# A change to a kernel

A Trainium2 kernel in raw Bass. Each change is traced through the code before it is run; then its result is given, and at the end why.

## The inputs

From the reference program:

~~~python
D_MODEL = 2048
BATCH = 1
SEQ = 256
DEPTH = 1
HEAD_DIM = 128
NSA_HEADS = 8
NSA_KV_HEADS = 2
NSA_GROUP = NSA_HEADS // NSA_KV_HEADS
CMP_BLOCK = 32
CMP_STRIDE = 16
SEL_BLOCK = 64
N_SEL = 16
WINDOW = 512
SEL_QUERY_BLOCK = 64
FORCE_BONUS = 1e4
DSA_HEADS = 8
KV_LATENT = 256
IDX_HEADS = 4
IDX_DIM = 64
DSA_TOPK_MAX = 256
QUERY_BLOCK = 128
GMLP_GROUPS = 8
GMLP_GROUP_DIM = 128
GMLP_WIDTH = GMLP_GROUPS * GMLP_GROUP_DIM
GMLP_CHUNK = 128
N_BRANCHES = 3
BRANCH_WIDTH = D_MODEL // 2
KV_COLS = NSA_KV_HEADS * HEAD_DIM
IN_SPLITS = (NSA_HEADS * HEAD_DIM,
             KV_COLS, KV_COLS,
             KV_COLS, KV_COLS,
             KV_COLS, KV_COLS,
             NSA_HEADS * 3,
             DSA_HEADS * HEAD_DIM,
             KV_LATENT,
             IDX_HEADS * IDX_DIM,
             IDX_DIM,
             IDX_HEADS,
             2 * GMLP_WIDTH,
             N_BRANCHES * D_MODEL)
IN_COLS = sum(IN_SPLITS)
N_GROUPS = 4
EXPERTS_PER_GROUP = 4
~~~

The reference program's inputs, by name, type and shape:

~~~text
x: float32 [1, 256, 2048]
w_in: float32 [1, 2048, 12380]
cmp_w1: float32 [1, 2, 4096, 128]
cmp_w2: float32 [1, 2, 128, 128]
cmp_pe: float32 [1, 2, 32, 128]
w_uk: float32 [1, 8, 256, 128]
w_uv: float32 [1, 8, 256, 128]
kv_norm_g: float32 [1, 256]
gmlp_ln_g: float32 [1, 1024]
gmlp_ln_b: float32 [1, 1024]
gmlp_w_s: float32 [1, 8, 128, 128]
gmlp_b_s: float32 [1, 8, 128]
w_branch: float32 [1, 3, 1024, 2048]
w_out: float32 [1, 2048, 2048]
ln1_g: float32 [1, 2048]
ln1_b: float32 [1, 2048]
router_group_w: float32 [1, 2048, 4]
router_group_b: float32 [1, 4]
router_expert_w: float32 [1, 2048, 16]
router_expert_b: float32 [1, 16]
expert_w_gate: float32 [1, 16, 2048, 512]
expert_w_up: float32 [1, 16, 2048, 512]
expert_w_down: float32 [1, 16, 512, 2048]
ln2_g: float32 [1, 2048]
ln2_b: float32 [1, 2048]
~~~

## The kernel

This version passes the check below. Parts that the changes do not touch are left out, as marked.

~~~python
from contextlib import ExitStack, contextmanager
import numpy as np
import concourse.bass as bass
from concourse import mybir
F32, F32R, I32 = mybir.dt.float32, mybir.dt.float32r, mybir.dt.int32
ALU, ACT, AX = mybir.AluOpType, mybir.ActivationFunctionType, mybir.AxisListType
P = 128
D = 2048
S = 256
T = S // P
KT = D // P
HEADS, KV, HD = 8, 2, 128
GROUP = HEADS // KV
CMP, STRIDE = 32, 16
NC = (S - CMP) // STRIDE + 1
LAT = 256
IH, ID = 4, 64
TOPK = min(256, S // 4)
GG = 8
W = 1024
NB = 3
NG, EG = 4, 4
NE = NG * EG
DE = 512
SLOTS = 64
PASSES = -(-S // SLOTS)
PAIRS = NE // 2
RC = 32
MRAW = 16
MU = 24
ALPHA = 2 ** 0.25
EPS = 1e-5
NEG = -1e30
TAKEN = -3e38
C_QA, C_KC, C_KS, C_KW, C_GN = 0, 1024, 1536, 2048, 2560
C_QB, C_CKV, C_QI, C_KI, C_UV, C_GM = 2584, 3608, 3864, 4120, 4188, 6236
LB = 4
NKI = ID + IH
NGN = HEADS * 3
NSM = NKI + NGN
UNIT = 2048
RAW, SPLIT = 6, 2
QUADS = KT // 4
class Chain:
    def __init__(self, eng, sem):
        self.eng, self.sem, self.n, self.off = eng, sem, 0, 0
    def link(self, ins):
        self.n += 1
        ins.then_inc(self.sem, 1)
        self.eng.wait_ge(self.sem, self.off + self.n)
    @contextmanager
    def loop(self, count, per):
        with self.eng.Fori(0, count) as i:
            n0, off0 = self.n, self.off
            self.off = off0 + i * per
            yield i
            assert self.n - n0 == per, (self.n - n0, per)
            self.off = off0
        self.n = n0 + per * count
def build(nc, A, out):
    offset = [1152]
    made = {}
    def at(name, off, shape, dt=F32):
        return nc.alloc_sbuf_tensor_at(name, shape, dt, offset=off)
    def sb(name, shape, dt=F32):
        size = -(-int(np.prod(shape[1:])) * 4 // 32) * 32
        off = offset[0]
        offset[0] += size
        assert offset[0] <= 229344, (name, offset[0])
        made[name] = off
        return at(name, off, shape, dt)
    with ExitStack() as ctx:
        def sem(name):
            return ctx.enter_context(nc.semaphore(name))
        w_in = A["w_in"][0]
        units = []
        def chunk_units(c0):
            for q in range(QUADS):
                src = w_in[q * 512:(q + 1) * 512, c0:c0 + 512].rearrange("(k p) n -> p k n", p=P)
                units.append((src, 4, 512))
        units.append((w_in[:, C_KI:C_KI + NKI].rearrange("(k p) n -> p k n", p=P), KT, NSM))
        chunks = {"small": (0, 0)}
        def chunk(name, c0):
            chunks[name] = (len(chunks), len(units))
            chunk_units(c0)
# ... lines 86 to 103 left out
        NCH = len(chunks)
        UB = QUADS + 2
        BR = [2, 0, 1]
        U1 = U0 + NB * 4 * UB
        assert UB % RAW == 0 and UB % SPLIT == 0
        def last(name):
            return chunks[name][1] + QUADS - 1
# ... lines 111 to 123 left out
        ident = sb("ident", [P, P])
# ... lines 125 to 143 left out
        bst, bag = sb("bst", [P, T, 4, 6]), sb("bag", [P, T, 2])
# ... lines 145 to 148 left out
        XP = CMP * KV * NC
# ... lines 150 to 176 left out
        mhi, mlo = at("mhi", O2, [P, KT, S], F32R), at("mlo", made["qaT"], [P, KT, S], F32R)
        xr = at("xr", made["xlo"], [P, T, D])
# ... lines 179 to 182 left out
        xT = at("xT", made["sig"], [P, 4, S])
# ... lines 184 to 191 left out
        def carve(which, name, shape, dt=F32):
            off = small[which]
            small[which] += -(-int(np.prod(shape[1:])) * 4 // 32) * 32
            return at(name, off, shape, dt)
# ... lines 196 to 198 left out
        wsl, lgT = carve(0, "wsl", [P, S], F32R), carve(0, "lgT", [P, S])
        assert small[0] <= made["ksT"] + 8192
        before, ones = carve(1, "before", [P, P]), carve(1, "ones", [P, P])
        iota64, iota4 = carve(1, "iota64", [P, SLOTS]), carve(1, "iota4", [P, NG])
        wr, br = carve(1, "wr", [P, KT, RC]), carve(1, "br", [P, NG + NE])
# ... lines 204 to 208 left out
        sel, comb, pos = (carve(1, n, [P, T, NE]) for n in ("sel", "comb", "pos"))
        cnt, runs = carve(1, "cnt", [P, PASSES]), carve(1, "runs", [P, 4], I32)
        warm, tot = carve(1, "warm", [P, 4]), carve(1, "tot", [P, T, NE])
        fold = carve(1, "fold", [P, NG + NE])
# ... lines 213 to 218 left out
        main = [ctx.enter_context(nc.psum_tensor(f"main{j}", [P, 2, 512], F32)) for j in range(2)]
        att = ctx.enter_context(nc.psum_tensor("att", [P, 4, 512], F32))
        def sems(names):
            return (sem(n) for n in names.split())
        landed = [sem(f"landed{j}") for j in range(RAW)]
        hi_done, lo_done, unit_used = sems("hi_done lo_done unit_used")
        chunk_out = sem("chunk_out")
        step_free = sem("step_free")
        pch, ach, dch = sems("pch ach dch")
# ... lines 228 to 236 left out
        p_ps, p_out, o_ps, o_hi, att_free = sems("p_ps p_out o_ps o_hi att_free")
        uk_in = [sem(f"uk_in{j}") for j in range(4)]
        kv_ps, kh_out, vh_out = sems("kv_ps kh_out vh_out")
        m_ps, m_hi, m_lo, xr_in, out_free = sems("m_ps m_hi m_lo xr_in out_free")
        l1_in, l1_var, l1_std, l1_mul, z_ok, acc_ok, gb_in, gb_ps, gb_out = sems(
            "l1_in l1_var l1_std l1_mul z_ok acc_ok gb_in gb_ps gb_out")
        wr_in, br_in, gw_ok, gs_ok, gs_ps, t_ps, t_out, lt_ps, lt_out, r_ps = sems(
            "wr_in br_in gw_ok gs_ok gs_ps t_ps t_out lt_ps lt_out r_ps")
        moe_const, sel_ok, eg_in, eg_out, ed_in, ed_out, pos_ps, np_ok = sems(
            "moe_const sel_ok eg_in eg_out ed_in ed_out pos_ps np_ok")
        mlanded = [sem(f"mlanded{j}") for j in range(MRAW)]
        m_used, hot_ok, cmb_ok, xg_ps, xg_out, ws_t, wsl_out = sems("m_used hot_ok cmb_ok xg_ps xg_out ws_t wsl_out")
        silu_ok, h_ok, ht_ps, ht_out, y_ps, y_out, sc_ps, sc_free, y_hi, y_lo = sems("silu_ok h_ok ht_ps ht_out y_ps y_out sc_ps sc_free y_hi y_lo")
        l2_in, l2_var, l2_std, l2_mul, z2_ok, centred, out_ok, out_ok_p, out_done = sems(
            "l2_in l2_var l2_std l2_mul z2_ok centred out_ok out_ok_p out_done")
        def view(tensor, slot, k, n):
            return tensor[:, slot, 0:k * n].rearrange("p (k n) -> p k n", n=n)
        def expert_unit(r, pair):
            e = pair * 2 + r % 2
            if r < 4 * QUADS:
                q, name = r // 4, ("expert_w_gate", "expert_w_up")[r % 4 // 2]
                rows = A[name][0, bass.ds(e, 1), q * 512:(q + 1) * 512, :]
                return rows.rearrange("a (p k) f -> p a (k f)", p=P)
            kf = (r - 4 * QUADS) // 2
            return A["expert_w_down"][0, bass.ds(e, 1), kf * P:(kf + 1) * P, :].rearrange("a p d -> p a d")
        blocks = [(n // 4, slice(n % 4 * 512, (n % 4 + 1) * 512)) for n in range(4 * T)]
        POOL_OUT, DVE_OUT = blocks[:3], blocks[3:]
        def moe_loads(sp):
            def load(r, pair, turn):
                slot = r % MRAW
                if turn is not None:
                    sp.wait_ge(m_used, turn)
                dst = mraw[slot][:].unsqueeze(1)
                sp.dma_start(dst, expert_unit(r % MU, pair)).then_inc(mlanded[slot], 16)
            def pair_of(m, r, ahead=0):
                return (m * 2 + r // MU + 2 * ahead + (PAIRS if r % MU >= 4 * QUADS else 0)) % PAIRS
            sp.wait_ge(unit_used, U1)
            for r in range(MRAW):
                if 4 <= r < 4 + RAW:
                    sp.wait_ge(lo_done, U1 + 11 + r - 4)
                if r == 4 + RAW:
                    sp.wait_ge(unit_used, U1 + 4 * QUADS)
                load(r, r // MU, None)
            sp.wait_ge(np_ok, 3)
            more = sp.value_load(runs[0:1, 2:3], min_val=PAIRS // 2 - 1, max_val=PAIRS // 2 * PASSES - 1)
            with sp.Fori(0, more) as m:
# ... lines 283 to 286 left out
            for r in range(MRAW, 2 * MU):
                load(r, PAIRS - 2 + r // MU, more * (2 * MU) + r - MRAW + 1)
            sp.wait_ge(acc_ok, 1)
            sp.dma_start(l2g[:], A["ln2_g"].to_broadcast([P, D])).then_inc(l2_in, 16)
            sp.dma_start(l2b[:], A["ln2_b"].to_broadcast([P, D])).then_inc(l2_in, 16)
        def moe_pe(pe, residual_T, route):
            residual_T(3)
            route(3)
            pe.wait_ge(lt_out, 1)
            for t in range(T):
                ins = pe.matmul(main[0][:, 1, t * 32:t * 32 + NG + NE], lgT[:, t * P:(t + 1) * P], fold[:],
                                start=(t == 0), stop=True, skip_group_check=True)
            ins.then_inc(r_ps, 1)
            pe.wait_ge(sel_ok, 1)
            pe.wait_ge(moe_const, 2)
            r_ = main[1][:, 0, :]
            flat = sel[:].rearrange("p t e -> p (t e)")
            pe.matmul(r_[:, 0:T * NE], before[:], flat, start=True, stop=True, skip_group_check=True)
            pe.matmul(r_[:, T * NE:2 * T * NE], ones[:], flat, start=False, stop=True,
                      skip_group_check=True).then_inc(pos_ps, 1)
            pe.wait_ge(np_ok, 1)
            pe.wait_ge(z_ok, T)
            def landed_unit(turn, r):
                value = 16 * (r // MRAW + 1)
                pe.wait_ge(mlanded[r % MRAW], value if turn is None else value + turn * (16 * (2 * MU // MRAW)))
            def gather(q):
                for k in range(4 * q, 4 * q + 4):
                    for t in range(T):
                        ins = pe.matmul(att[:, q, k % 4 * P:(k % 4 + 1) * P], xr[:, t, k * P:(k + 1) * P], hot[:, t, :],
                                        start=(k % 4 == 0 and t == 0), stop=(t == 1), skip_group_check=True)
                ins.then_inc(xg_ps, 1)
            def scatter(c, before):
                pe.wait_ge(y_lo, before * 4 + c + 1)
                for t in range(T):
                    n = 2 * c + t
                    if n >= 2:
                        pe.wait_ge(sc_free, before * 8 + n)
                    rows = wsl[:, t * P:(t + 1) * P]
                    pe.matmul(main[1][:, n % 2, :], rows, yhi[:, c % 2, :], start=True, stop=False)
                    pe.matmul(main[1][:, n % 2, :], rows, ylo[:, c % 2, :], start=False, stop=True).then_inc(sc_ps, 1)
            def step(turn, r0, m):
                def gate_up(q):
# ... lines 329 to 341 left out
                def put(c):
                    if turn is not None:
                        scatter(c, m - 1)
# ... lines 345 to 355 left out
                pe.wait_ge(cmb_ok, 1 + m)
                pe.wait_ge(sc_free, 1 + m * 8)
                for t in range(T):
                    pe.transpose(main[1][:, 1, t * P:(t + 1) * P], hot[:, t, :], ident[:])
# ... lines 360 to 373 left out
                for f in range(DE // P):
# ... lines 375 to 378 left out
                    for c in range(4):
                        for a in range(2):
# ... lines 381 to 386 left out
                            elif f == DE // P - 1 and a == 1:
                                ins.then_inc(y_ps, 1)
            pe.wait_ge(sc_free, 1)
            step(None, 0, 0)
            pe.wait_ge(np_ok, 3)
            more = pe.value_load(runs[0:1, 2:3], min_val=PAIRS // 2 - 1, max_val=PAIRS // 2 * PASSES - 1)
            with pe.Fori(0, more) as turn:
# ... lines 394 to 396 left out
            for n, (t, cols) in enumerate(blocks):
                if t == 0:
                    pe.wait_ge(y_out, 1 + n)
                if n >= 2:
                    pe.wait_ge(sc_free, more * 16 + 8 + n)
                pe.matmul(main[1][:, n % 2, :], wsl[:, t * P:(t + 1) * P].bitcast(F32), ysb[:, cols],
                          start=True, stop=True).then_inc(sc_ps, 1)
        def act_tail(act, copy_T):
            copy_T(2)
            act.activation(warm[:, 0:1], rowok[:], ACT.Sqrt)
            copy_T(3)
            act.wait_ge(l1_var, 1)
            act.activation(rstd[:], bag[:, :, 1], ACT.Sqrt).then_inc(l1_std, 1)
            act.wait_ge(lt_ps, 1)
            act.activation(lgT[:], att[:, 3, 0:S], ACT.Copy).then_inc(lt_out, 1)
            act.wait_ge(l1_mul, 1)
            for t in range(T):
                act.activation(xr[:, t, :], xr[:, t, :], ACT.Identity, bias=nmr[:, t:t + 1],
                               scale=rstd[:, t:t + 1]).then_inc(z_ok, 1)
            act.activation(warm[:, 1:2], rowok[:], ACT.Exp)
            act.wait_ge(eg_in, 1)
# ... lines 418 to 420 left out
            act.activation(warm[:, 2:3], rowok[:], ACT.Silu)
            act.wait_ge(np_ok, 4)
            less = act.value_load(runs[0:1, 3:4], min_val=PAIRS - 1, max_val=PAIRS * PASSES - 1)
            def pair_step(m, final):
# ... lines 425 to 431 left out
                act.activation(wsl[:], main[1][:, 1, 0:S], ACT.Copy)
                act.activation(wc[:], main[1][:, 1, S:S + 2], ACT.Copy).then_inc(wsl_out, 1)
                act.wait_ge(m_used, 4 * QUADS + m * MU)
                for j in range(2):
                    cols = slice(j * 256, (j + 1) * 256)
                    act.activation(hh[:, cols], main[0][:, 0, cols], ACT.Silu).then_inc(silu_ok, 1)
                for j in range(2):
                    act.wait_ge(ht_ps, 1 + j + m * 2)
# ... lines 440 to 463 left out
            act.activation(rstd[:, 1:2], bag[:, 1, 1:2], ACT.Sqrt).then_inc(l2_std, 1)
            for n, (t, cols) in enumerate(POOL_OUT):
                act.wait_ge(out_ok_p, n + 1)
                act.dma_start(out[0, t * P:(t + 1) * P, cols], acc[:, t, cols]).then_inc(out_done, 16)
        def dve_moe(dve, ch):
            link = ch.link
            dve.wait_ge(r_ps, 1)
            dve.wait_ge(moe_const, 3)
            psl = main[0][:, 1, 0:64].rearrange("p (t n) -> p t n", t=T)[:, :, 0:NG + NE]
            for t in range(T):
                ins = dve.scalar_tensor_tensor(lg[:, t, :], psl[:, t, :], rstd[:, t:t + 1], ein[:, t, :], ALU.mult, ALU.add)
            link(ins)
            rows = T * (1 + NG)
            def fours(x):
                return x[:].rearrange("p t (r e) -> p (t r) e", e=4)
            def each(x):
                return x[:].rearrange("p t r -> p (t r)")
            io4 = iota4[:].unsqueeze(1).to_broadcast([P, rows, 4])
            def first_max(dst, x, top):
                link(dve.tensor_reduce(each(top), fours(x), AX.X, ALU.max))
                link(dve.tensor_tensor(fours(dst), fours(x), each(top).unsqueeze(2).to_broadcast([P, rows, 4]), ALU.is_equal))
                link(dve.tensor_tensor(fours(dst), fours(dst), io4, ALU.mult))
                link(dve.tensor_reduce(each(tmin), fours(dst), AX.X, ALU.min))
                link(dve.tensor_tensor(fours(dst), io4, each(tmin).unsqueeze(2).to_broadcast([P, rows, 4]), ALU.is_equal))
# ... lines 488 to 496 left out
                                        ein[:, t, NG:].rearrange("p (g e) -> p g e", g=NG), ohb[:, t], ALU.mult)
            ins.then_inc(sel_ok, 1)
            link(dve.tensor_tensor(ed4[:], ed4[:], oh1[:, :, 0:NG], ALU.mult))
            dve.tensor_reduce(ed[:], ed4[:], AX.X, ALU.add).then_inc(ed_in, 1)
            dve.wait_ge(pos_ps, 1)
            r_ = main[1][:, 0, :]
            tile_n = r_[:, T * NE:2 * T * NE].rearrange("p (t e) -> p t e", t=T)
            dve.tensor_copy(pos[:, 0, :], r_[:, 0:NE])
            dve.tensor_copy(pos[:, 1, :], r_[:, NE:2 * NE])
            dve.tensor_copy(tot[:], tile_n).then_inc(sc_free, 1)
            dve.wait_ge(sc_free, 1)
            dve.tensor_tensor(pos[:, 1, :], pos[:, 1, :], tot[:, 0, :], ALU.add)
            link(dve.tensor_tensor(tot[:, 0, :], tot[:, 0, :], tot[:, 1, :], ALU.add))
            link(dve.tensor_reduce(cnt[:, 0:1], tot[:, 0, :], AX.X, ALU.max))
            for c in range(1, PASSES):
                ins = dve.tensor_scalar(cnt[:, c:c + 1], cnt[:, 0:1], float(c * SLOTS), float(PAIRS), ALU.is_gt, ALU.mult)
            link(ins)
            link(dve.tensor_reduce(cnt[:, 0:1], cnt[:, 1:PASSES], AX.X, ALU.add))
            for n, (a, b) in enumerate(((0.5, PAIRS / 2), (1.0, PAIRS), (0.5, PAIRS / 2 - 1), (1.0, PAIRS - 1))):
                dve.tensor_scalar(runs[:, n:n + 1], cnt[:, 0:1], a, float(b), ALU.mult, ALU.add).then_inc(np_ok, 1)
            def slots(pair, n):
                for t in range(T):
                    for a in range(2):
                        e = bass.ds(pair * 2 + a, 1) if n is not None else slice(a, a + 1)
                        ins = dve.tensor_scalar(hot[:, t, a * SLOTS:(a + 1) * SLOTS], iota64[:], pos[:, t, e], sel[:, t, e],
                                                ALU.is_equal, ALU.mult)
                ins.then_inc(hot_ok, 1)
            def slot_weights(pair, n):
                for t in range(T):
                    for a in range(2):
                        e = bass.ds(pair * 2 + a, 1) if n is not None else slice(a, a + 1)
                        ins = dve.tensor_scalar(cmb[:, t, a * SLOTS:(a + 1) * SLOTS], iota64[:], pos[:, t, e], comb[:, t, e],
                                                ALU.is_equal, ALU.mult)
                ins.then_inc(cmb_ok, 1)
                dve.wait_ge(cmb_ok, 1 if n is None else n)
                pe_ = pos[:, :, bass.ds(pair * 2, 2) if n is not None else slice(0, 2)]
                dve.tensor_scalar(pe_, pe_, float(-SLOTS), None, ALU.add)
            slots(0, None)
            dve.wait_ge(eg_out, 1)
            link(dve.tensor_reduce(gp[:], eg[:], AX.X, ALU.add))
            link(dve.reciprocal(gp[:], gp[:]))
            dve.wait_ge(ed_out, 1)
            link(dve.tensor_scalar(wt1[:], ed[:], 1.0, None, ALU.add))
            link(dve.reciprocal(wt1[:], wt1[:]))
            link(dve.tensor_tensor(wt1[:], wt1[:], gp[:], ALU.mult))
# ... lines 542 to 565 left out
            dve.wait_ge(acc_ok, 1)
            dve.wait_ge(np_ok, 4)
            less = dve.value_load(runs[0:1, 3:4], min_val=PAIRS - 1, max_val=PAIRS * PASSES - 1)
            def add(m, n, t, cols):
                dve.wait_ge(sc_ps, n + 1 + m * 8)
                dve.tensor_tensor(acc[:, t, cols], acc[:, t, cols], main[1][:, n % 2, :], ALU.add).then_inc(sc_free, 1)
            def gated(m):
                dve.wait_ge(wsl_out, 1 + m)
                for j in range(2):
                    cols = slice(j * 256, (j + 1) * 256)
                    dve.wait_ge(silu_ok, 1 + j + m * 2)
                    dve.scalar_tensor_tensor(hh[:, cols], hh[:, cols], wc[:, 0:1], main[0][:, 1, cols], ALU.mult,
                                             ALU.mult).then_inc(h_ok, 1)
            def put(m):
                for c in range(4):
                    dve.wait_ge(y_hi, 1 + c + m * 4)
                    dve.tensor_tensor(ylo[:, c % 2, :], att[:, c, :], yhi[:, c % 2, :].bitcast(F32),
                                      ALU.subtract).then_inc(y_lo, 1)
                    for b in ([], [0], [1], [2, 3])[c]:
                        for t in range(T):
                            add(m, 2 * b + t, t, slice(b * 512, (b + 1) * 512))
            def final_adds(m):
                for n, (t, cols) in enumerate(blocks):
                    add(m, n, t, cols)
                    if n:
                        statistics(m, n - 1)
                    if n == 5:
                        variance(0)
                    if n == 6:
                        scale(0)
            def statistics(m, n):
                t, cols = blocks[n]
                dve.wait_ge(sc_free, n + 2 + m * 8)
                ins = dve.bn_stats(bst[:, t, n % 4, :], acc[:, t, cols])
                if n % 4 == 3:
                    link(ins)
            def variance(t):
                link(dve.bn_aggr(bag[:, t, :], bst[:, t].rearrange("p a b -> p (a b)")))
                dve.tensor_scalar(bag[:, t, 1:2], bag[:, t, 1:2], EPS, None, ALU.add).then_inc(l2_var, 1)
            def scale(t):
                dve.wait_ge(l2_std, t + 1)
                link(dve.reciprocal(rstd[:, t:t + 1], rstd[:, t:t + 1]))
                if t == 0:
                    dve.scalar_tensor_tensor(nmr[:, t:t + 1], bag[:, t, 0:1], -1.0, rstd[:, t:t + 1], ALU.mult,
                                             ALU.mult).then_inc(l2_mul, 1)
# ... lines 611 to 621 left out
            def second(n):
                t, cols = DVE_OUT[n]
                dve.wait_ge(centred, n + 1)
                dve.scalar_tensor_tensor(acc[:, t, cols], acc[:, t, cols], rstd[:, t:t + 1], l2b[:, cols], ALU.mult,
                                         ALU.add).then_inc(out_ok, 1)
# ... lines 627 to 632 left out
                    second(n - 1)
            second(len(DVE_OUT) - 1)
        def dve_tail(dve, link, lo_at, merged):
            def residual(c):
                if c == 0:
                    dve.wait_ge(xr_in, 16)
                dve.wait_ge(unit_used, U1 + (c + 1) * QUADS)
                cols = slice(c * 512, (c + 1) * 512)
                for t in range(T):
                    ins = dve.scalar_tensor_tensor(xr[:, t, cols].rearrange("p (k m) -> p k m", k=4),
                                                   xres[:, t, cols].rearrange("p (m k) -> p k m", k=4), ALPHA,
                                                   main[(NCH + c) % 2][:, t, :].rearrange("p (m k) -> p k m", k=4),
                                                   ALU.mult, ALU.add)
                ins.then_inc(out_free, 1)
                dve.wait_ge(out_free, c + 1)
                for t in range(T):
                    ins = dve.bn_stats(bst[:, t, c, :], xr[:, t, cols])
                return ins
            for u in range(U1 + 2, U1 + 16):
                lo_at(u)
# ... lines 653 to 656 left out
                if u == U1 + 12:
                    dve.wait_ge(gw_ok, 1)
                    dve.tensor_reduce(sums[:, 0, :], wr[:, :, 0:NG + NE].rearrange("p k n -> p n k"), AX.X, ALU.add)
                    dve.tensor_reduce(sums[:, 1, :], bw[:].rearrange("p k n -> p n k"), AX.X, ALU.add).then_inc(gs_ok, 1)
            dve.wait_ge(gs_ps, 1)
            dve.wait_ge(br_in, 32)
            tot_gb = att[:, 2, 64:64 + 2 * (NG + NE)].rearrange("p (a n) -> p a n", a=2)
            dve.tensor_copy(gbr[:, 0, :], tot_gb[:, 0, :])
# ... lines 665 to 680 left out
        def _(sp):
            def load_x(q):
                cols = slice(q * 512, (q + 1) * 512)
                sp.dma_start(xin[:, :, cols], A["x"][0].rearrange("(t p) d -> p t d", p=P)[:, :, cols]).then_inc(x_in[q], 16)
            for q in range(QUADS):
                load_x(q)
            def load(u, slot, src, k, n, turn=None):
                if turn is None:
                    if u >= RAW:
                        sp.wait_ge(lo_done, u - RAW + 1)
                else:
                    sp.wait_ge(lo_done, turn)
                width = src.shape[-1]
                sp.dma_start(view(raw, slot, k, n)[:, :, 0:width], src).then_inc(landed[slot], 16)
# ... lines 695 to 714 left out
            for dst, name in ((wrg, "router_group_w"), (wre, "router_expert_w")):
                sp.dma_start(dst[:].rearrange("p (q k) n -> p q (k n)", k=4),
                             A[name][0].rearrange("(q p k) n -> p q (k n)", p=P, k=4)).then_inc(wr_in, 16)
            sp.dma_start(br[:, 0:NG], A["router_group_b"].to_broadcast([P, NG])).then_inc(br_in, 16)
            sp.dma_start(br[:, NG:NG + NE], A["router_expert_b"].to_broadcast([P, NE])).then_inc(br_in, 16)
            sp.dma_start(l1g[:], A["ln1_g"].to_broadcast([P, D])).then_inc(l1_in, 16)
            sp.dma_start(l1b[:], A["ln1_b"].to_broadcast([P, D])).then_inc(l1_in, 16)
# ... lines 722 to 735 left out
        def _(pool):
# ... lines 737 to 771 left out
            pool.affine_select(out=before[:], in_=before[:], compare_op=ALU.is_ge, fill=0.0, base=-1,
                               pattern=[[1, P]], channel_multiplier=-1).then_inc(moe_const, 1)
            pool.memset(ones[:], 1.0).then_inc(moe_const, 1)
            pool.iota(iota4[:], pattern=[[1, NG]], base=-8, channel_multiplier=0, allow_small_or_imprecise_dtypes=True)
            pool.iota(iota64[:], pattern=[[1, SLOTS]], base=0, channel_multiplier=0,
# ... lines 777 to 780 left out
            pool.memset(wr[:, :, NG + NE:], 0.0)
            pool.wait_ge(wr_in, 32)
            pool.wait_ge(gb_out, 1)
            for src, n0, n in ((wrg, 0, NG), (wre, NG, NE)):
                pool.tensor_tensor(bw[:, :, n0:n0 + n], src[:], gbT[:, KT:].unsqueeze(2).to_broadcast([P, KT, n]), ALU.mult)
                ins = pool.tensor_tensor(wr[:, :, n0:n0 + n], src[:], gbT[:, 0:KT].unsqueeze(2).to_broadcast([P, KT, n]), ALU.mult)
            ins.then_inc(gw_ok, 1)
            pool.wait_ge(l2_in, 32)
            for n, (t, cols) in enumerate(POOL_OUT):
# ... lines 790 to 792 left out
        N_CONST = 1 + 2 * T + HEADS + 1
        @block.tensor
        def _(pe):
            pe.wait_ge(consts, 1)
            pe.wait_ge(pe_in, 16)
            pe.transpose(att[:, 0, 0:2 * CMP], pein[:], ident[0:2 * CMP, 0:2 * CMP]).then_inc(pe_ps, 1)
            for j in range(KT // 2):
                if j % 2 == 0:
# ... lines 801 to 809 left out
                ins.then_inc(x_ps, 1)
            def mm3(o, ah, al, bh, bl, start, stop, skip=False):
                pe.matmul(o, ah, bh, start=start, stop=False, skip_group_check=skip)
                pe.matmul(o, ah, bl, start=False, stop=False, skip_group_check=skip)
                return pe.matmul(o, al, bh, start=False, stop=stop, skip_group_check=skip)
            def tokens(o, k, t, bh, bl, start, stop, skip=False):
                cols = slice(t * P, (t + 1) * P)
                return mm3(o, xhi[:, k, cols], xlo[:, k, cols], bh, bl, start, stop, skip)
            def features(o, k, wh, wl, start, stop, skip=False):
                return mm3(o, wh, wl, xhi[:, k, :], xlo[:, k, :], start, stop, skip)
            def unit_ready(u):
                pe.wait_ge(lo_done, u + 1)
            def start_chunk(name):
                c = chunks[name][0]
                if c >= 2:
                    pe.wait_ge(chunk_out, c - 1)
                return main[c % 2], chunks[name][1]
# ... lines 827 to 879 left out
            def index_key(u):
                if u == last("ckv"):
                    pe.wait_ge(chunk_out, 1)
                    pe.wait_ge(pe_out, 1)
                    for t in range(T):
                        pe.transpose(att[:, 1, t * P:t * P + NSM], smT[0:NSM, t * P:(t + 1) * P], ident[0:NSM, 0:NSM])
                    for j in range(2):
                        ins = pe.matmul(att[j * ID:(j + 1) * ID, 0, 0:S], ident[0:ID, 0:ID], smT[0:ID, :],
                                        start=True, stop=True)
                    ins.then_inc(ki_ps, 1)
            mixed_chunk("ckv", 256, 0, index_key)
            def index_scores(u):
                if u == chunks["kcvc"][1] + 2:
                    pe.wait_ge(ki_out, 1)
                    pe.wait_ge(chunk_out, 2)
                    for h in range(IH):
                        rows = slice(h % 2 * ID, h % 2 * ID + ID)
                        for q in range(T):
                            ins = pe.matmul(att[:, h, q * P:(1 + 2 * q) * P if q else P],
                                            qiT[rows, h // 2, q * P:(q + 1) * P], kiT[rows, 0:(q + 1) * P],
                                            start=(q == 0), stop=True, skip_group_check=True)
                    ins.then_inc(ix_ps, 1)
            feature_chunk("kcvc", index_scores)
            def latent_T(u):
                if u == last("slc"):
                    pe.wait_ge(c_norm, T)
                    pe.wait_ge(ix_sum, 1)
                    for c in range(LAT // P):
                        for t in range(T):
                            ins = pe.transpose(att[:, 2, (c * T + t) * P:(c * T + t + 1) * P],
                                               ctm[:, t, c * P:(c + 1) * P], ident[:])
                    ins.then_inc(c_ps, 1)
# ... lines 912 to 955 left out
            def spatial(u):
                if u == last("qb1"):
                    pe.wait_ge(v_ok, T)
                    pe.wait_ge(ws_ok, 1)
                    pe.wait_ge(c_out, 1)
                    pe.wait_ge(cc_out, 2)
                    for g in range(GG):
                        for c in range(T):
                            ins = pe.matmul(att[:, g // 2, (g % 2 * T + c) * P:(g % 2 * T + c + 1) * P],
                                            vt[:, c, g * HD:(g + 1) * HD], wsT[:, g, :], start=True, stop=True,
                                            skip_group_check=True)
                    ins.then_inc(mix_ps, 1)
# ... lines 968 to 984 left out
            def transposes(n_done, nsa):
                pe.wait_ge(s_scaled, n_done)
                for a in range(2):
                    for s_ in range(2 if nsa else 1):
                        seg = 2 * a + s_ if nsa else a
                        for blk in range(3):
                            ins = pe.transpose(att[:, seg, blk * P:(blk + 1) * P], sP[:, seg, blk * P:(blk + 1) * P], ident[:])
                        if nsa:
                            ins = pe.transpose(att[0:NC, seg, 3 * P:4 * P], sC[:, a, s_, 0:NC], ident[:])
                ins.then_inc(p_ps, 1)
# ... lines 995 to 1027 left out
            def merged(c):
                pe.wait_ge(step_free, 10 + c)
                for j in (2 * c, 2 * c + 1):
                    if j >= 4:
                        pe.wait_ge(m_lo, j - 3)
                    for kk in range(2):
                        for t in range(T):
                            k = 2 * j + kk
                            ins = pe.transpose(att[:, j % 4, (kk * T + t) * P:(kk * T + t + 1) * P],
                                               acc[:, t, k * P:(k + 1) * P], ident[:])
                    ins.then_inc(m_ps, 1)
            def step(b, i):
# ... lines 1040 to 1042 left out
                for j in range(UB):
                    u = ub + j
                    if j == 0:
                        pe.wait_ge(chunk_out, NCH + it + i)
                    if j == QUADS:
                        pe.wait_ge(step_free, 1 + it + i)
# ... lines 1049 to 1052 left out
                    for kk in range(4):
                        for t in range(T):
# ... lines 1055 to 1057 left out
                            else:
                                k = 4 * (j - QUADS) + kk
                                cols = slice(t * P, (t + 1) * P)
                                ins = mm3(main[y][:, t, :], src[:, 0, k, cols], src[:, 1, k, cols],
                                          wh[:, kk, :], wl[:, kk, :], k == 0, k == HEADS - 1)
                    ins.then_inc(unit_used, 1)
                    if b == 0:
                        if j == 0:
# ... lines 1066 to 1088 left out
            step(2, 3)
            def residual_T(c):
                pe.wait_ge(out_free, c + 1)
                if c:
                    pe.wait_ge(t_out, c)
                for kk in range(4):
                    for t in range(T):
                        k = 4 * c + kk
                        ins = pe.transpose(att[:, kk // 2, (kk % 2 * T + t) * P:(kk % 2 * T + t + 1) * P],
                                           xr[:, t, k * P:(k + 1) * P], ident[:])
                ins.then_inc(t_ps, 1)
            def route(c):
                pe.wait_ge(t_out, c + 1)
                pe.wait_ge(gw_ok, 1)
                for kk in range(4):
                    ins = pe.matmul(att[kk * RC:(kk + 1) * RC, 3, 0:S], wr[:, 4 * c + kk, :], xT[:, kk, :], start=(c == 0),
                                    stop=(c == 3), skip_group_check=True)
                if c == 3:
                    ins.then_inc(lt_ps, 1)
            pe.wait_ge(chunk_out, NCH + 12)
            for c in range(4):
                ps = main[(NCH + c) % 2]
                if c >= 2:
                    pe.wait_ge(out_free, c - 1)
                for q in range(QUADS):
                    u = U1 + c * QUADS + q
                    unit_ready(u)
                    if c == 0:
                        pe.wait_ge(m_lo, 2 * q + 2)
                    wh, wl = view(whi, u % SPLIT, 4, 512), view(wlo, u % SPLIT, 4, 512)
                    for kk in range(4):
                        for t in range(T):
                            k = 4 * q + kk
                            cols = slice(t * P, (t + 1) * P)
                            ins = mm3(ps[:, t, :], mhi[:, k, cols], mlo[:, k, cols], wh[:, kk, :], wl[:, kk, :],
                                      k == 0, k == KT - 1)
                    ins.then_inc(unit_used, 1)
                    if u == U1:
                        merged(3)
                    n = u - U1
                    if n == 4:
                        pe.wait_ge(gb_in, 32)
                        for k in range(4):
                            ins = pe.transpose(att[:, 2, k * 8:(k + 1) * 8], gb[:].rearrange("r (m k) -> r k m", k=4)[:, k, :],
                                               ident[0:2 * QUADS, 0:2 * QUADS])
                        ins.then_inc(gb_ps, 1)
                    if n in (6, 10, 14):
                        residual_T(n // 4 - 1)
                    if n in (8, 12, 15):
                        route((n + 1) // 4 - 2)
                    if n == 13:
                        pe.wait_ge(gs_ok, 1)
                        pe.wait_ge(moe_const, 2)
                        pe.matmul(att[:, 2, 64:64 + 2 * (NG + NE)], ones[:], sums[:].rearrange("p a n -> p (a n)"), start=True,
                                  stop=True).then_inc(gs_ps, 1)
            moe_pe(pe, residual_T, route)
        @block.scalar
        def _(act):
# ... lines 1147 to 1149 left out
            def hi(u, slot, turn=None, n=UNIT, wait=None):
                turn = turn if turn is not None else u // RAW
                act.wait_ge(landed[slot], 16 * (turn + 1))
                if wait is not None:
                    act.wait_ge(unit_used, wait)
                act.activation(whi[:, u % SPLIT, 0:n], raw[:, slot, 0:n], ACT.Copy).then_inc(hi_done, 1)
            def hi_at(u):
                if u == 0:
                    act.wait_ge(gn_in, 16)
                hi(u, u % RAW, n=(KT * NSM if u == 0 else UNIT), wait=u - SPLIT + 1 if u >= SPLIT else None)
            def evacuate(name):
                c, u0 = chunks[name]
                act.wait_ge(unit_used, (u0 + QUADS) if name != "small" else 1)
                ps = main[c % 2]
                flat = lambda ap: ap.rearrange("p a b -> p (a b)")
                if name == "small":
                    act.activation(smT[0:NSM, :], ps[0:NSM, 0, 0:S], ACT.Copy).then_inc(chunk_out, 1)
                elif name == "ckv":
                    act.activation(flat(ctm[:]), ps[:, 1, :], ACT.Copy).then_inc(ach, 1)
                    act.activation(flat(qiT[:]), ps[:, 0, :], ACT.Copy).then_inc(chunk_out, 1)
                elif name == "kcvc":
                    act.activation(flat(kcT[:]), ps[:, 0, :], ACT.Copy)
                    act.activation(flat(vcT[:]), ps[:, 1, :], ACT.Copy).then_inc(chunk_out, 1)
                elif name in ("slc", "win"):
                    k_, v_ = (ksT, vs) if name == "slc" else (kwT, vw)
                    act.activation(flat(k_[:]), ps[:, 0, :], ACT.Copy)
                    act.activation(flat(v_[:]), ps[:, 1, :], ACT.Copy).then_inc(chunk_out, 1)
                elif name[0] == "q":
                    dst = qaT if name[1] == "a" else qbT
# ... lines 1179 to 1196 left out
            def extra(u):
# ... lines 1198 to 1215 left out
                if u == w1u + 5:
                    act.wait_ge(unit_used, w1u + 4)
                    for j in range(2):
                        ins = act.activation(cs[0:LB * KV * NC, j, :], att[0:LB * KV * NC, 3 - 2 * j, :], ACT.Copy)
# ... lines 1220 to 1241 left out
            for j in range(KT // 2):
                act.wait_ge(x_ps, j + 1)
                act.activation(xhi[:, 2 * j:2 * j + 2, :].rearrange("p k s -> p (k s)"),
                               main[j % 4 // 2][:, j % 2, :], ACT.Copy).then_inc(x_hi, 1)
            for u in range(U0):
                hi_at(u)
# ... lines 1248 to 1274 left out
            def merged(c):
                for j in (2 * c, 2 * c + 1):
                    act.wait_ge(m_ps, j + 1)
                    act.activation(mhi[:, 2 * j:2 * j + 2, :].rearrange("p k s -> p (k s)"), att[:, j % 4, :],
                                   ACT.Copy).then_inc(m_hi, 1)
# ... lines 1280 to 1326 left out
            def copy_T(c):
                act.wait_ge(t_ps, c + 1)
                act.activation(xT[:].rearrange("p k s -> p (k s)"), att[:, 0:2, :].rearrange("p a s -> p (a s)"),
                               ACT.Copy).then_inc(t_out, 1)
# ... lines 1331 to 1346 left out
            def lo(u, slot, value, n=UNIT):
                dve.wait_ge(hi_done, value)
                dve.tensor_tensor(wlo[:, u % SPLIT, 0:n], raw[:, slot, 0:n], whi[:, u % SPLIT, 0:n].bitcast(F32),
                                  ALU.subtract).then_inc(lo_done, 1)
            def lo_at(u):
                lo(u, u % RAW, u + 1, KT * NSM if u == 0 else UNIT)
            def qseg(tensor, q):
                return tensor[:, P:3 * P] if q else tensor[:, 0:P]
            def top_rounds(n):
                for _ in range(n):
                    for q in range(T):
                        link(dve.max(top8[:, q, :], qseg(score, q)))
                        link(dve.match_replace(qseg(score, q), top8[:, q, :], qseg(score, q), TAKEN))
# ... lines 1360 to 1511 left out
            def merged(c):
                for j in (2 * c, 2 * c + 1):
                    dve.wait_ge(m_hi, j + 1)
                    dst = (slice(None), slice(2 * j, 2 * j + 2))
                    dve.tensor_tensor(mlo[dst].rearrange("p k s -> p (k s)"), att[:, j % 4, :],
                                      mhi[dst].rearrange("p k s -> p (k s)").bitcast(F32), ALU.subtract).then_inc(m_lo, 1)
# ... lines 1518 to 1558 left out
_INS = ["x", "w_in", "cmp_w1", "cmp_w2", "cmp_pe", "w_uk", "w_uv", "kv_norm_g", "gmlp_ln_g", "gmlp_ln_b", "gmlp_w_s",
        "gmlp_b_s", "w_branch", "w_out", "ln1_g", "ln1_b", "router_group_w", "router_group_b", "router_expert_w",
        "router_expert_b", "expert_w_gate", "expert_w_up", "expert_w_down", "ln2_g", "ln2_b"]
def kernel(**inputs):
# ... lines 1563 to 1568 left out
    for name in _INS:
        a = _np.ascontiguousarray(inputs[name])
        arrays[f"in_{name}_dram"] = a
        args[name] = nc.dram_tensor(f"in_{name}_dram", a.shape, _mybir.dt.from_np(a.dtype), kind="ExternalInput").ap()
    out = nc.dram_tensor("out_dram", (1, S, D), _mybir.dt.float32, kind="ExternalOutput").ap()
# ... lines 1574 to 1577 left out
~~~

## The check

Each version is built for the chip and then run in the instruction-level simulator with its race detector on. The run must end, and the outputs must be finite and agree with the reference within bounds. A version can fail by a data race, a semaphore race, a deadlock, NaN or inf, wrong values, a read of memory that it has not written, or a refusal by the build. The simulator fills memory that was never written with NaN and refuses most reads of bytes that still belong to an earlier tile. The race detector takes semaphore waits and drains, with what follows from them, as order. Queue order serves between TensorE's matmuls and transposes, except in the row-tile case below; on another engine it does not order a compute instruction's write after an earlier compute instruction's read, whatever the distance. It also counts as data races, when nothing orders them, two engines on one PSUM bank and 32-partition quadrant, reads included; two matmuls from different row tiles of one tiling mode into one bank and quadrant; and two Pool instructions in which different Q7 cores both read or both write the same 16 partitions, the cores being counted from each operand's start partition. A wait on an engine's compute instruction covers its earlier compute instructions. Most reads of SBUF or PSUM bytes last written under another tensor's name are refused, padding included.

## Change 1, to the kernel above

~~~diff
--- before.py
+++ after.py
@@ -240,8 +240,8 @@
         m_ps, m_hi, m_lo, xr_in, out_free = sems("m_ps m_hi m_lo xr_in out_free")
         l1_in, l1_var, l1_std, l1_mul, z_ok, acc_ok, gb_in, gb_ps, gb_out = sems(
             "l1_in l1_var l1_std l1_mul z_ok acc_ok gb_in gb_ps gb_out")
-        wr_in, br_in, gw_ok, gs_ok, gs_ps, t_ps, t_out, lt_ps, lt_out, r_ps = sems(
-            "wr_in br_in gw_ok gs_ok gs_ps t_ps t_out lt_ps lt_out r_ps")
+        rt_ok, rs_ok, tt_ps, tt_out, lf_ps, wr_in, br_in, gw_ok, gs_ok, gs_ps, t_ps, t_out, lt_ps, lt_out, r_ps = sems(
+            "rt_ok rs_ok tt_ps tt_out lf_ps wr_in br_in gw_ok gs_ok gs_ps t_ps t_out lt_ps lt_out r_ps")
         moe_const, sel_ok, eg_in, eg_out, ed_in, ed_out, pos_ps, np_ok = sems(
             "moe_const sel_ok eg_in eg_out ed_in ed_out pos_ps np_ok")
         mlanded = [sem(f"mlanded{j}") for j in range(MRAW)]
@@ -290,21 +290,34 @@
             sp.dma_start(l2g[:], A["ln2_g"].to_broadcast([P, D])).then_inc(l2_in, 16)
             sp.dma_start(l2b[:], A["ln2_b"].to_broadcast([P, D])).then_inc(l2_in, 16)
         def moe_pe(pe, residual_T, route):
-            residual_T(3)
-            route(3)
+            bank = main[(NCH + 2) % 2][:, 0, :]
+            lt = bank[:, 0:T * 32].rearrange("p (t n) -> p t n", t=T)[:, :, 0:NG + NE]
             pe.wait_ge(lt_out, 1)
+            pe.wait_ge(out_free, 3)
             for t in range(T):
-                ins = pe.matmul(main[0][:, 1, t * 32:t * 32 + NG + NE], lgT[:, t * P:(t + 1) * P], fold[:],
-                                start=(t == 0), stop=True, skip_group_check=True)
-            ins.then_inc(r_ps, 1)
+                pe.matmul(lt[:, t, :], lgT[:, t * P:(t + 1) * P], fold[:], start=(t == 0), stop=False,
+                          skip_group_check=True)
+            for t in range(T):
+                pe.wait_ge(rs_ok, 1 + t)
+                pe.wait_ge(t_out, 3)
+                for kk in range(4):
+                    k = 12 + kk
+                    ins = pe.transpose(att[:, t, kk * P:(kk + 1) * P], xr[:, t, k * P:(k + 1) * P], ident[:])
+                ins.then_inc(tt_ps, 1)
+            for t in range(T):
+                pe.wait_ge(tt_out, 1 + t)
+                for kk in range(4):
+                    ins = pe.matmul(lt[:, t, :], xT[:, kk, t * P:(t + 1) * P], wr[:, 12 + kk, 0:NG + NE], start=False,
+                                    stop=(kk == 3), skip_group_check=True)
+                ins.then_inc(lf_ps, 1)
             pe.wait_ge(sel_ok, 1)
             pe.wait_ge(moe_const, 2)
             r_ = main[1][:, 0, :]
             flat = sel[:].rearrange("p t e -> p (t e)")
-            pe.matmul(r_[:, 0:T * NE], before[:], flat, start=True, stop=True, skip_group_check=True)
-            pe.matmul(r_[:, T * NE:2 * T * NE], ones[:], flat, start=False, stop=True,
+            pe.matmul(r_[:, 0:T * NE], before[:], flat, start=True, stop=False, skip_group_check=True)
+            pe.matmul(r_[:, NE:T * NE], ones[:], sel[:, 0, :], start=False, stop=True,
                       skip_group_check=True).then_inc(pos_ps, 1)
-            pe.wait_ge(np_ok, 1)
+            pe.matmul(main[1][:, 1, 0:T * NE], ones[:], flat, start=True, stop=True).then_inc(r_ps, 1)
             pe.wait_ge(z_ok, T)
             def landed_unit(turn, r):
                 value = 16 * (r // MRAW + 1)
@@ -403,12 +416,15 @@
                           start=True, stop=True).then_inc(sc_ps, 1)
         def act_tail(act, copy_T):
             copy_T(2)
+            act.wait_ge(lt_ps, 1)
+            act.activation(lgT[:], att[:, 3, 0:S], ACT.Copy).then_inc(lt_out, 1)
             act.activation(warm[:, 0:1], rowok[:], ACT.Sqrt)
-            copy_T(3)
+            for t in range(T):
+                act.wait_ge(tt_ps, 1 + t)
+                act.activation(xT[:, :, t * P:(t + 1) * P], att[:, t, :].rearrange("p (k s) -> p k s", s=P),
+                               ACT.Copy).then_inc(tt_out, 1)
             act.wait_ge(l1_var, 1)
             act.activation(rstd[:], bag[:, :, 1], ACT.Sqrt).then_inc(l1_std, 1)
-            act.wait_ge(lt_ps, 1)
-            act.activation(lgT[:], att[:, 3, 0:S], ACT.Copy).then_inc(lt_out, 1)
             act.wait_ge(l1_mul, 1)
             for t in range(T):
                 act.activation(xr[:, t, :], xr[:, t, :], ACT.Identity, bias=nmr[:, t:t + 1],
@@ -467,9 +483,9 @@
                 act.dma_start(out[0, t * P:(t + 1) * P, cols], acc[:, t, cols]).then_inc(out_done, 16)
         def dve_moe(dve, ch):
             link = ch.link
-            dve.wait_ge(r_ps, 1)
+            dve.wait_ge(lf_ps, T)
             dve.wait_ge(moe_const, 3)
-            psl = main[0][:, 1, 0:64].rearrange("p (t n) -> p t n", t=T)[:, :, 0:NG + NE]
+            psl = main[(NCH + 2) % 2][:, 0, 0:64].rearrange("p (t n) -> p t n", t=T)[:, :, 0:NG + NE]
             for t in range(T):
                 ins = dve.scalar_tensor_tensor(lg[:, t, :], psl[:, t, :], rstd[:, t:t + 1], ein[:, t, :], ALU.mult, ALU.add)
             link(ins)
@@ -500,20 +516,7 @@
             dve.tensor_reduce(ed[:], ed4[:], AX.X, ALU.add).then_inc(ed_in, 1)
             dve.wait_ge(pos_ps, 1)
             r_ = main[1][:, 0, :]
-            tile_n = r_[:, T * NE:2 * T * NE].rearrange("p (t e) -> p t e", t=T)
-            dve.tensor_copy(pos[:, 0, :], r_[:, 0:NE])
-            dve.tensor_copy(pos[:, 1, :], r_[:, NE:2 * NE])
-            dve.tensor_copy(tot[:], tile_n).then_inc(sc_free, 1)
-            dve.wait_ge(sc_free, 1)
-            dve.tensor_tensor(pos[:, 1, :], pos[:, 1, :], tot[:, 0, :], ALU.add)
-            link(dve.tensor_tensor(tot[:, 0, :], tot[:, 0, :], tot[:, 1, :], ALU.add))
-            link(dve.tensor_reduce(cnt[:, 0:1], tot[:, 0, :], AX.X, ALU.max))
-            for c in range(1, PASSES):
-                ins = dve.tensor_scalar(cnt[:, c:c + 1], cnt[:, 0:1], float(c * SLOTS), float(PAIRS), ALU.is_gt, ALU.mult)
-            link(ins)
-            link(dve.tensor_reduce(cnt[:, 0:1], cnt[:, 1:PASSES], AX.X, ALU.add))
-            for n, (a, b) in enumerate(((0.5, PAIRS / 2), (1.0, PAIRS), (0.5, PAIRS / 2 - 1), (1.0, PAIRS - 1))):
-                dve.tensor_scalar(runs[:, n:n + 1], cnt[:, 0:1], a, float(b), ALU.mult, ALU.add).then_inc(np_ok, 1)
+            link(dve.tensor_copy(pos[:].rearrange("p t e -> p (t e)"), r_[:, 0:T * NE]))
             def slots(pair, n):
                 for t in range(T):
                     for a in range(2):
@@ -532,6 +535,17 @@
                 pe_ = pos[:, :, bass.ds(pair * 2, 2) if n is not None else slice(0, 2)]
                 dve.tensor_scalar(pe_, pe_, float(-SLOTS), None, ALU.add)
             slots(0, None)
+            dve.wait_ge(r_ps, 1)
+            dve.tensor_copy(tot[:].rearrange("p t e -> p (t e)"), main[1][:, 1, 0:T * NE]).then_inc(sc_free, 1)
+            dve.wait_ge(sc_free, 1)
+            link(dve.tensor_tensor(tot[:, 0, :], tot[:, 0, :], tot[:, 1, :], ALU.add))
+            link(dve.tensor_reduce(cnt[:, 0:1], tot[:, 0, :], AX.X, ALU.max))
+            for c in range(1, PASSES):
+                ins = dve.tensor_scalar(cnt[:, c:c + 1], cnt[:, 0:1], float(c * SLOTS), float(PAIRS), ALU.is_gt, ALU.mult)
+            link(ins)
+            link(dve.tensor_reduce(cnt[:, 0:1], cnt[:, 1:PASSES], AX.X, ALU.add))
+            for n, (a, b) in enumerate(((0.5, PAIRS / 2), (1.0, PAIRS), (0.5, PAIRS / 2 - 1), (1.0, PAIRS - 1))):
+                dve.tensor_scalar(runs[:, n:n + 1], cnt[:, 0:1], a, float(b), ALU.mult, ALU.add).then_inc(np_ok, 1)
             dve.wait_ge(eg_out, 1)
             link(dve.tensor_reduce(gp[:], eg[:], AX.X, ALU.add))
             link(dve.reciprocal(gp[:], gp[:]))
@@ -636,13 +650,25 @@
             def residual(c):
                 if c == 0:
                     dve.wait_ge(xr_in, 16)
-                dve.wait_ge(unit_used, U1 + (c + 1) * QUADS)
+                if c < 3:
+                    dve.wait_ge(unit_used, U1 + (c + 1) * QUADS)
                 cols = slice(c * 512, (c + 1) * 512)
                 for t in range(T):
+                    if c == 3:
+                        if t == 0:
+                            dve.wait_ge(rt_ok, 1)
+                        else:
+                            dve.wait_ge(unit_used, U1 + 4 * QUADS)
                     ins = dve.scalar_tensor_tensor(xr[:, t, cols].rearrange("p (k m) -> p k m", k=4),
                                                    xres[:, t, cols].rearrange("p (m k) -> p k m", k=4), ALPHA,
                                                    main[(NCH + c) % 2][:, t, :].rearrange("p (m k) -> p k m", k=4),
                                                    ALU.mult, ALU.add)
+                    if c == 3:
+                        ins.then_inc(rs_ok, 1)
+                        dve.wait_ge(rs_ok, t + 1)
+                        ins = dve.bn_stats(bst[:, t, c, :], xr[:, t, cols])
+                if c == 3:
+                    return ins
                 ins.then_inc(out_free, 1)
                 dve.wait_ge(out_free, c + 1)
                 for t in range(T):
@@ -1102,8 +1128,8 @@
                 pe.wait_ge(gw_ok, 1)
                 for kk in range(4):
                     ins = pe.matmul(att[kk * RC:(kk + 1) * RC, 3, 0:S], wr[:, 4 * c + kk, :], xT[:, kk, :], start=(c == 0),
-                                    stop=(c == 3), skip_group_check=True)
-                if c == 3:
+                                    stop=(c == 2), skip_group_check=True)
+                if c == 2:
                     ins.then_inc(lt_ps, 1)
             pe.wait_ge(chunk_out, NCH + 12)
             for c in range(4):
@@ -1116,12 +1142,16 @@
                     if c == 0:
                         pe.wait_ge(m_lo, 2 * q + 2)
                     wh, wl = view(whi, u % SPLIT, 4, 512), view(wlo, u % SPLIT, 4, 512)
-                    for kk in range(4):
-                        for t in range(T):
-                            k = 4 * q + kk
-                            cols = slice(t * P, (t + 1) * P)
-                            ins = mm3(ps[:, t, :], mhi[:, k, cols], mlo[:, k, cols], wh[:, kk, :], wl[:, kk, :],
-                                      k == 0, k == KT - 1)
+                    last_unit = u == U1 + 4 * QUADS - 1
+                    for j in range(4 * T):
+                        kk, t = (j % 4, j // 4) if last_unit else (j // T, j % T)
+                        k = 4 * q + kk
+                        cols = slice(t * P, (t + 1) * P)
+                        ins = mm3(ps[:, t, :], mhi[:, k, cols], mlo[:, k, cols], wh[:, kk, :], wl[:, kk, :],
+                                  k == 0, k == KT - 1)
+                        if last_unit and j == 3:
+                            ins.then_inc(rt_ok, 1)
+                            route(2)
                     ins.then_inc(unit_used, 1)
                     if u == U1:
                         merged(3)
@@ -1134,8 +1164,8 @@
                         ins.then_inc(gb_ps, 1)
                     if n in (6, 10, 14):
                         residual_T(n // 4 - 1)
-                    if n in (8, 12, 15):
-                        route((n + 1) // 4 - 2)
+                    if n in (8, 12):
+                        route(n // 4 - 2)
                     if n == 13:
                         pe.wait_ge(gs_ok, 1)
                         pe.wait_ge(moe_const, 2)
~~~

### Trace

1. The hunks in order.
- H1: new semaphores `rt_ok rs_ok tt_ps tt_out lf_ps`.
- H2 (`moe_pe`): `residual_T(3)` and `route(3)` go. The fold matmul moves to `main[(NCH+2)%2][:, 0]`. Chunk 3 is transposed per t into `att[:, t]` and multiplied straight into `lt`. Positions accumulate in `main[1][:, 0, 0:32]`, totals go to `main[1][:, 1, 0:32]` and raise `r_ps`. `pe.wait_ge(np_ok, 1)` is removed.
- H3 (`act_tail`): the `lgT` copy moves up; `copy_T(3)` becomes two per-t copies into `xT`.
- H4: DVE waits `lf_ps >= 2` and reads the new bank.
- H5, H6: one copy of `pos`; the count block moves behind `slots(0, None)`.
- H7: `residual(3)` runs per t, with `rt_ok`, `rs_ok`.
- H8 to H10: `route` ends at c = 2; the last unit runs t-major, with `route(2)` after j = 3.

2. Last unit, u = U1+15, ps = `main[(NCH+3)%2]`. j = 0..3 gives t = 0, k = 12..15 (bank 0 of ps); j = 4..7 gives t = 1 (bank 1). `rt_ok` rides on the j = 3 matmul. `ins` is reassigned at j = 7, so `unit_used` rides on another instruction and reaches U1+16. DVE reads bank 0 after `rt_ok >= 1` while PE writes `att[:, 3]` and bank 1: different banks. t = 1 waits `unit_used >= U1+16`. Both reads are ordered.

3. Can `route(2)` inside the unit hang? It waits `t_out >= 3`. `residual_T(2)` at n = 14 raises `t_ps` to 3, and `copy_T(2)` opens `act_tail`, after the `hi` copies. Of PE, the `hi` of U1+15 waits only for `unit_used >= U1+14`, and PE has passed `unit_ready(U1+15)` already. `copy_T(2)` needs nothing later from PE. `lt_ps` becomes 1, ACT copies `lgT`, `lt_out` becomes 1. No cycle forms.

4. Fold bank. `main[(NCH+2)%2][:, 0]` was last read by `residual(2)`; `pe.wait_ge(out_free, 3)` covers that. t = 0 has `start=True` on columns 0:20, t = 1 writes 32:52 with `start=False`. The Trainium skill, page "PSUM — Partial Sum Buffer", states that the first flag clears the written-bits of the whole bank on the quadrants written, and that a later matmul overwrites where the bit is clear and adds where it is set. So t = 1 overwrites, and the chunk 3 matmuls add on both regions. Its warning about two open groups is met: only one `start=True` falls in this bank. Shapes: `xT[:, kk, 128 cols]` stationary, `wr[:, 12+kk, 0:20]` moving, output [128, 20].

5. Transposes into `att[:, t]`. The earlier reader `copy_T(2)` is covered by `t_out >= 3`; the `xr` write by `rs_ok >= 1+t`. `bn_stats` only reads `xr`. ACT reads `att[:, 0]` at `tt_ps >= 1` while PE writes `att[:, 1]`. ACT overwrites `xT` columns after `tt_ps`, raised by PE instructions later than `route(2)`, the last reader. ACT's in-place `Identity` on `xr` follows `tt_ps >= 2`, so the transposes have finished reading. DVE reads `psl` at `lf_ps >= 2`, after all eight matmuls. This group closes.

6. Positions. `before` with `start=True` writes columns 0:32 and sets their bits; `ones @ sel[:, 0, :]` adds tile 0 totals on columns 16:32, the same sum the old `tensor_tensor` formed. Both follow `sel_ok`, raised by DVE after `residual(3)` and the `psl` read. The totals matmul writes `main[1][:, 1]` while DVE may copy from `main[1][:, 0]`: separate banks. `sc_free >= 1` covers the `tot` copy and the earlier `pos` copy before `step` reuses `main[1]`. `link` counts: one added, none lost inside a loop.

7. Removed wait `np_ok >= 1`. Printed order after it: `pe.wait_ge(z_ok, T)`, then `pe.wait_ge(sc_free, 1)`, then `step(None, 0, 0)`. `sc_free >= 1` orders everything DVE issued up to the `tot` copy, `slots` included. The old wait also covered the `cnt` and `runs` writes; PE reads `runs` only after `np_ok >= 3`, still in place. The rest of `step` is left out.

8. What does ACT lose by moving the `lgT` copy earlier? `lgT` is carved in region 0, bounded by `made["ksT"] + 8192`. The old copy came after `t_ps >= 4` and `l1_var`; the new one comes after `lt_ps`, raised in the middle of the last unit. PE's remaining matmuls read `mhi` (at `O2`), `mlo` (at `qaT`), `whi`, `wlo`. `mlo` is 16·256·4 = 16384 bytes from `qaT`. The allocations that fix `O2` and the start of region 0 are left out, so no overlap can be shown.

9. Aliases. `xr` sits at `xlo`, `xT` at `sig`; names and writers are unchanged. `sp.wait_ge(unit_used, U1 + 4 * QUADS)` is still reached. `rs_ok`: DVE raises it to 1, waits 1, raises it to 2, waits 2; PE waits 1 then 2; one incrementer, in order.

10. What DVE runs around `residual(3)`. The call sites (lines 653 to 656 and 665 to 680) are left out. The returned `ins` is the last `bn_stats`, as before, and carries no increment. `out_free` now ends at 3, not 4. PE's printed waits on it: `residual_T(c)` waits c+1 for c ≤ 2, the main loop waits c−1 ≤ 2, the new wait is 3. All are met. A wait for 4 in omitted lines would hang, but none is printed.

11. DVE neighbours in H6. `slots` reads `pos` after the linked copy. The `tot` copy writes `tot`, its first write, then `sc_free >= 1` orders the add. The old `pos[:, 1]` add is gone. `slot_weights` later rewrites `pos`, behind `cmb_ok`. DVE's read of `att[:, 2, 64:104]` (`tot_gb`) is in bank 2, while the new PE writes use banks 0, 1, 3; ACT touches bank 3, then 0 and 1. In `residual(3)`, the `bn_stats` of t = 0 reads `xr[:, 0]` and the next instruction writes `xr[:, 1]`, other bytes.

12. The early DVE start. `residual(3)` at t = 0 no longer waits for U1+16. It writes `xr[:, 0, 1536:2048]` and reads `xres`; PE's remaining last-unit matmuls and `route(2)` read `mhi`, `mlo`, `whi`, `wlo`, `xT`, `wr`, none at `xlo`. `route(2)` writes `att[:, 3]`; the earlier ACT reads of that bank (`merged`) were covered before `route(0)` through `m_lo` and `t_out`. If NCH is even, the fold bank is `main[0][:, 0]`, which `gate_up` rewrites after `sel_ok`; if odd, it is `main[1][:, 0]`, rewritten by `before` after `sel_ok`. Either parity is ordered.

13. Weighing. No printed line gives a fault. The riskiest new access is DVE's read of ps bank 0 in mid-unit, closed by `dve.wait_ge(rt_ok, 1)` and the t-major order; next is the `xT` overwrite, closed by `act.wait_ge(tt_ps, 1 + t)`. The open risks are the earlier `lgT` write and the dropped `np_ok` wait, both depending on omitted lines, and either would show as a data race. The forecast is a pass.

Verdict before the run: it passes the check (chance of passing: 66 in 100).

### Result

The version passed the check.

## Why change 1 passed

A near version failed with a data race:

~~~text
PsumBankConflict: PSUM bank conflict (core 0): DVE READ(main1) and the earlier PE WRITE(main1) both use PSUM bank 2, partitions 0-31, and nothing orders them: the earlier instruction is PE instruction #4762 and engine DVE is only synchronized with PE instructions through #4761.
Prior Instruction I-4861 :  PE Matmult out=[dt.float32@main1_set+32:[[1024, 128], [1, 32]]] in=[dt.float32@sel_176_set:[[32, 128], [1, 32]], dt.float32@ones_158_set:[[128, 128], [1, 128]]] start_tensor_calc=False stop_tensor_calc=True tile_size=(128, 128) tile_position=(0, 0)  update:S[r_ps]++1
[cut]
~~~

From that version to this one:

~~~diff
--- before.py
+++ after.py
@@ -318,6 +318,5 @@
             pe.matmul(r_[:, NE:T * NE], ones[:], sel[:, 0, :], start=False, stop=True,
                       skip_group_check=True).then_inc(pos_ps, 1)
-            pe.matmul(r_[:, T * NE:2 * T * NE], ones[:], flat, start=False, stop=True,
-                      skip_group_check=True).then_inc(r_ps, 1)
+            pe.matmul(main[1][:, 1, 0:T * NE], ones[:], flat, start=True, stop=True).then_inc(r_ps, 1)
             pe.wait_ge(z_ok, T)
             def landed_unit(turn, r):
@@ -538,5 +537,5 @@
             slots(0, None)
             dve.wait_ge(r_ps, 1)
-            dve.tensor_copy(tot[:].rearrange("p t e -> p (t e)"), r_[:, T * NE:2 * T * NE]).then_inc(sc_free, 1)
+            dve.tensor_copy(tot[:].rearrange("p t e -> p (t e)"), main[1][:, 1, 0:T * NE]).then_inc(sc_free, 1)
             dve.wait_ge(sc_free, 1)
             link(dve.tensor_tensor(tot[:, 0, :], tot[:, 0, :], tot[:, 1, :], ALU.add))
~~~

The exposed place is the new totals matmul, `ones[:]` times `flat`, which PE issues right after the matmul that raises `pos_ps`. The totals now come after `pos_ps`. So the matmul can run while DVE, released by `dve.wait_ge(pos_ps, 1)`, copies `r_[:, 0:T * NE]` into `pos`.

The rule is stated by the check and by the Trainium skill, page "PSUM — Partial Sum Buffer": two engines on one bank and quadrant collide even at disjoint columns. Message and page agree.

The near version wrote the totals to `r_[:, T * NE:2 * T * NE]`, columns 32:64 of the bank holding the positions. The message names that write: I-4861, `main1_set+32`, update of `r_ps`, PE instruction #4762. DVE is synchronized only through #4761, the `pos_ps` matmul just before it. The reader's own line is cut, but the `pos` copy is the only DVE read of `main1` between the waits on `pos_ps` and `r_ps`.

This version writes `main[1][:, 1, 0:T * NE]`, the other bank, with its own `start=True`. The `tot` copy reads it behind `dve.wait_ge(r_ps, 1)`. In the original kernel the totals shared the bank safely because that matmul itself raised `pos_ps`. A chip run of either version: not run.

The trace in hindsight. The forecast was right. Step 6 decided it: "separate banks" for the totals matmul against the `pos` copy, the line the near version lacked. Step 13 left this access out of its ranking of risks.

Step 7 is false in "The old wait also covered the `cnt` and `runs` writes": `np_ok >= 1` covers the `cnt` writes but only the first of the four `runs` writes. Step 11 is loose in "the new PE writes use banks 0, 1, 3": the `route(2)` write to `att[:, 3]` is moved rather than new, but the step's point, that bank 2 is not written, stands.

Steps 7, 8, 10 and 12 rested on left-out lines: the body of `step` with its `gate_up`, the allocations and the `residual` call sites. The waits that step 12 names for `merged` and `att[:, 3]` are printed. The pass settles these for the simulator: no race from the earlier `lgT` write or the dropped `np_ok` wait, no hang on `out_free`.

To carry over. When a matmul is moved behind the one whose semaphore releases another engine's PSUM read, check that it writes a different bank (or quadrant) from that read, or that a wait orders it after the read; different columns of the same bank still collide when nothing orders them.
